# Hybrid transformer block with three attention stages and gated feed-forwards

A Trainium2 kernel in raw Bass, and a series of changes to it. Each change is traced through the code, then its result is given.

`program` records operations in one list per engine; `play` later emits each list with its waits and increments. A token is a semaphore and a count, so a consumer waits for the producer's count, and lists such as `pbfree`, `ptfree` and `pfree` carry the token of a buffer's last reader. Weights stream through `raw` and are split into high and low float32r parts for the matrix multiplies. Three attention stages follow one another: causal with a cumulative bias, differential with two score maps per head, and neighbourhood, each running scores, maximum, exponential, transpose and value product. Stage memory is cut from the area `W`, which is rewound between stages after `fence()` has collected the last tokens.

## The inputs

The reference program's inputs, by name, type and shape:

~~~text
x: float32 [1, 1024, 1024]
norm1_g: float32 [1, 1024]
w_in: float32 [1, 1024, 2312]
b_f: float32 [1, 8]
q_norm_g: float32 [1, 64]
k_norm_g: float32 [1, 64]
conv_dw_w: float32 [1, 31, 256]
conv_dw_b: float32 [1, 256]
conv_ln_g: float32 [1, 256]
conv_ln_b: float32 [1, 256]
conv_pw_w: float32 [1, 256, 256]
pool_w: float32 [1, 4, 64, 64]
pool_scale: float32 [1, 256]
w_out: float32 [1, 1024, 1024]
norm2_g: float32 [1, 1024]
w_up: float32 [1, 1024, 5632]
ffn_dw_w: float32 [1, 3, 5632]
w_down: float32 [1, 2816, 1024]
pre_mix_w_2: float32 [1, 1024]
w_in_2: float32 [1, 1024, 5120]
b_gate_2: float32 [1, 2048]
lambda_q1_2: float32 [1, 64]
lambda_k1_2: float32 [1, 64]
lambda_q2_2: float32 [1, 64]
lambda_k2_2: float32 [1, 64]
subln_w_2: float32 [1, 128]
rpb_2: float32 [1, 8, 15, 31]
w_branch_a_2: float32 [1, 512, 1024]
w_branch_b_2: float32 [1, 512, 1024]
w_out_2: float32 [1, 1024, 1024]
post_mix_w_2: float32 [1, 1024]
pre_ffn_w_2: float32 [1, 1024]
w_gate_2: float32 [1, 1024, 2816]
w_up_2: float32 [1, 1024, 2816]
w_down_2: float32 [1, 2816, 1024]
post_ffn_w_2: float32 [1, 1024]
~~~

## The kernel

This version passes the check below. Parts that the changes do not touch are left out, as marked.

~~~python
from contextlib import ExitStack
import numpy as np
import concourse.bass as bass
from concourse import mybir
F32 = mybir.dt.float32
F32R = mybir.dt.float32r
ALU = mybir.AluOpType
ACT = mybir.ActivationFunctionType
AX = mybir.AxisListType.X
P = 128
S = 1024
NT = 8
EPS = 1e-6
NEG = -1e30
NFF = 22
CH = [(0, 5), (5, 10), (10, 14), (14, 18), (18, 22)]
NU = 6
NRAW = 2
BASE = 16512
TOP = 229344
VEC = {}
_n = 0
# ... lines 23 to 27 left out
NVEC = _n
C_ID, C_MASK, C_ONE, C_BLK, C_INV, C_EPS, C_IW = 0, 128, 256, 384, 386, 418, 419
NCST = 424
WST = {"win": 1024, "wv": 1024, "pw": 256, "poolw": 128, "wout": 1024, "up": 1024, "w2in": 1024,
       "w2v": 1024, "wa": 512, "wb": 512, "w2out": 1024, "gu": 1024, "fg": 64}
class Engine:
    def __init__(self, sem):
        self.sem, self.n, self.ops, self.seen = sem, 0, [], {}
    def wait(self, *toks):
        for t in toks:
            if t is None:
                continue
            if isinstance(t, list):
                self.wait(*t)
                continue
            key = id(t[0])
            if self.seen.get(key, 0) < t[1]:
                self.seen[key] = t[1]
                self.ops.append((0, t[0], t[1]))
    def do(self, fn, *toks, sig=True):
        self.wait(*toks)
        if not sig:
            self.ops.append((1, fn, None))
            return None
        self.n += 1
        self.ops.append((2, fn, self.sem))
        return (self.sem, self.n)
    def dma(self, ds, out, in_, *toks):
        self.wait(*toks)
        out, in_ = [x.bitcast(F32) if x.dtype == F32R else x for x in (out, in_)]
        ds.n += 16
        self.ops.append((3, lambda e: e.dma_start(out, in_), ds.sem))
        return (ds.sem, ds.n)
    def last(self):
        return (self.sem, self.n) if self.n else None
    def play(self, e):
        for kind, a, b in self.ops:
            if kind == 0:
                e.wait_ge(a, b)
            elif kind == 1:
                a(e)
            elif kind == 2:
                a(e).then_inc(b, 1)
            else:
                a(e).then_inc(b, 16)
class DSem:
    def __init__(self, sem):
        self.sem, self.n = sem, 0
    def last(self):
        return (self.sem, self.n) if self.n else None
def program(nc, io, plan):
    ctx = ExitStack()
    nsb = [0]
    def sem(name):
        return ctx.enter_context(nc.semaphore(name))
    class Area:
        def __init__(self, lo, hi):
            self.lo, self.at, self.hi = lo, lo, hi
        def reset(self):
            self.at = self.lo
        def get(self, name, shape, dt=F32):
            size = int(np.prod(shape[1:])) * 4
            nsb[0] += 1
            t = nc.alloc_sbuf_tensor_at(f"{name}_{nsb[0]}", list(shape), dt, offset=self.at)
            self.at += (size + 31) // 32 * 32
            assert self.at <= self.hi, (name, self.at - self.hi)
            return t
# ... lines 95 to 100 left out
    AH = allsb.get("AH", [P, NT, S], F32R)
    AL = allsb.get("AL", [P, NT, S], F32R)
# ... lines 103 to 105 left out
    W = Area(allsb.at, TOP)
    psb = [ctx.enter_context(nc.psum_tensor(f"ps{i}", [P, 2, 512], F32)) for i in range(4)]
    def pair(i):
        return psb[i][:, :, :].rearrange("p a b -> p (a b)")
    def bank(b):
        return psb[b // 2][:, b % 2, :]
    PE, ACTE, DVE, POOL, SP = (Engine(sem(n)) for n in ("s_pe", "s_act", "s_dve", "s_pool", "s_sp"))
# ... lines 113 to 116 left out
    def V(name, i=0, p0=0, p1=P):
        return vec[p0:p1, VEC[name][0] + i:VEC[name][0] + i + 1]
    def mm(out, l, r, start, stop, *toks, sig=False):
        return PE.do(lambda e: e.matmul(out, l, r, start=start, stop=stop), *toks, sig=sig)
    def act(out, in_, f, *toks, **kw):
        return ACTE.do(lambda e: e.activation(out, in_, f, **kw), *toks)
    def tt(out, a, b, op, *toks, eng=None):
        return (eng or DVE).do(lambda e: e.tensor_tensor(out, a, b, op), *toks)
    def stt(out, a, s, b, o0, o1, *toks):
        return DVE.do(lambda e: e.scalar_tensor_tensor(out=out, in0=a, scalar=s, in1=b, op0=o0, op1=o1), *toks)
    def tsc(out, a, s1, s2, o0, o1, *toks, eng=None):
        if s2 is None:
            return (eng or DVE).do(lambda e: e.tensor_scalar(out, a, s1, None, o0), *toks)
        return (eng or DVE).do(lambda e: e.tensor_scalar(out, a, s1, s2, o0, o1), *toks)
    def f(ap):
        return ap.bitcast(F32)
    dcst = DSem(sem("d_cst"))
    cur = {"fence": None}
    def fence():
        cur["fence"] = [e.last() for e in (PE, ACTE, DVE, POOL)] + [d.last() for d in dsems]
# ... lines 137 to 145 left out
        def __init__(self):
            self.i = self.nload = self.nsplit = 0
            self.loadtok, self.splittok, self.donetok = [], [], []
        def _load(self):
            s = self.nload
            name, idx, w = plan[s]
            slot = s % NRAW
            toks = self.splittok[s - NRAW] if s >= NRAW else None
            self.loadtok.append(SP.dma(d_raw[slot], raw[:, slot, 0:w], io["w_" + name][idx, :, 0:w], toks))
            self.nload += 1
        def _split(self):
            s = self.nsplit
            w = plan[s][2]
            slot, r = s % 2, s % NRAW
            done = self.donetok[s - 2] if s >= 2 else None
            th = act(wh[:, slot, 0:w], raw[:, r, 0:w], ACT.Copy, self.loadtok[s], done)
            tl = tt(wl[:, slot, 0:w], raw[:, r, 0:w], f(wh[:, slot, 0:w]), ALU.subtract, th, done)
            self.splittok.append([th, tl])
            self.nsplit += 1
        def get(self, name, idx, w):
            seen.append((name, idx, w))
            if plan is None:
                self.i += 1
                return wh[:, self.i % 2, 0:w], wl[:, self.i % 2, 0:w], None
            s = self.i
            assert plan[s] == (name, idx, w)
            n = len(plan)
            while self.nload < min(n, s + 1):
                self._load()
            while self.nsplit < min(n, s + 2):
                while self.nload < min(n, self.nsplit + 1):
                    self._load()
                self._split()
            while self.nload < min(n, self.nsplit + NRAW):
                self._load()
            self.i += 1
            return wh[:, s % 2, 0:w], wl[:, s % 2, 0:w], self.splittok[s]
        def done(self, tok):
            self.donetok.append(tok)
    st = Stream()
    def gemm(name, idx, hi, lo, toks, nk, pr, m=P):
        h, l, tw = st.get(name, idx, nk * m)
        for half in range(2):
# ... lines 189 to 199 left out
    def free(pr, tok):
        pfree[2 * pr] = pfree[2 * pr + 1] = tok
    Ah = [AH[:, k, :] for k in range(NT)]
    Al = [AL[:, k, :] for k in range(NT)]
    def split(hi, lo, src, tsrc, tfree):
        th = act(hi, src, ACT.Copy, tsrc, tfree)
        return [th, tt(lo, src, f(hi), ALU.subtract, th, tsrc, tfree)]
# ... lines 207 to 209 left out
    sfree = {"scol": None}
    def stat_cols(srcs, rhs, ncol, scale, dest, tsrc):
        out = bank(7)
        for t in range(NT):
            for j, s in enumerate(srcs):
                tk = mm(out[:, t * ncol:t * ncol + ncol], s[:, t * 128:t * 128 + 128], rhs, j == 0,
                        j == len(srcs) - 1, tsrc, pfree[7], sig=(t == NT - 1 and j == len(srcs) - 1))
        w = NT * ncol
        ta = act(scol[:, 0:w], out[:, 0:w], ACT.Sqrt, tk, sfree["scol"], bias=epsc, scale=scale)
        pfree[7] = ta
        tr = DVE.do(lambda e: e.reciprocal(dest, scol[:, 0:w]), ta, sfree.get("dest"))
        sfree["scol"] = tr
        return tr, tk
    def rows(rc, ncol, pr, trc):
        m = P // ncol
        for t in range(NT):
            for c in range(ncol):
                l = rc[:, t * ncol + c:t * ncol + c + 1].to_broadcast([P, m])
                tk = mm(pair(pr)[c * m:c * m + m, t * 128:t * 128 + 128], l, ident, True, True, trc,
                        pfree[2 * pr + t // 4], sig=(t == NT - 1 and c == ncol - 1))
        return tk
# ... lines 231 to 236 left out
        def __init__(self, gname, area):
            self.g = gname
            self.sq = [area.get("sq", [P, S]) for _ in range(2)]
            self.acc = area.get("sqacc", [P, S])
            self.sqf = [cur["fence"], cur["fence"]]
            self.tacc = None
            self.tok = [None] * NT
            self.af = cur["fence"]
# ... lines 245 to 257 left out
        def finish(self, rb, tfree):
            tr, _ = stat_cols([self.acc[:, :]], ones[:, 0:1], 1, 1.0 / 1024, rcols[:, 0:8], self.tacc)
            tk = rows(rcols[:, 0:8], 1, 2, tr)
            t = act(rb[:, :], pair(2), ACT.Copy, tk, tfree)
            free(2, t)
            return t, tr
    RB = W.get("RB", [P, S])
# ... lines 265 to 277 left out
    T = [W.get("T", [P, S]) for _ in range(3)]
    HL = [[W.get("HL", [P, S], F32R) for _ in range(2)] for _ in range(2)]
# ... lines 280 to 289 left out
    def bg(n):
        for _ in range(n):
            if bgq:
                bgq.pop(0)()
    prn = [0]
    def nextpair():
        prn[0] ^= 1
        return prn[0]
# ... lines 298 to 315 left out
        def tap(j, ct=ct):
            w = V("dww", ct * 31 + j)
            src = hp[:, j:j + S]
            if j == 0:
                tconv[ct] = tsc(cacc[ct][:, :], src, w, V("dwb", ct), ALU.mult, ALU.add, tconv[ct], cur["fence"])
            else:
                tconv[ct] = stt(cacc[ct][:, :], src, w, cacc[ct][:, :], ALU.mult, ALU.add, tconv[ct])
            if j == 30:
                hpfree[0] = tconv[ct]
# ... lines 325 to 350 left out
    def qk_first(tag, i, tk, pr, n):
        t = tt(T[n % 2][:, :], pair(pr), RB[:, :], ALU.mult, tk, tRB, fT[n % 2])
        free(pr, t)
        ts = act(T[2][:, :], T[n % 2][:, :], ACT.Square, t, fT[2])
        return t, ts
# ... lines 356 to 403 left out
    def v2_emit(dst, tf, vtok):
        def emit(tok, b, tk):
            vt = T[2][:, (tok % 2) * 512:(tok % 2) * 512 + 512]
            t = act(vt, bank(b), ACT.Copy, tk, trc_cur[0], tf[tok % 2], fT[2], scale=rc8[:, tok:tok + 1])
            pfree[b] = t
            src = vt.rearrange("p (a c d) -> p a c d", a=4, c=2)
            hi = dst[:, tok, :, 0::3, :]
            lo = dst[:, tok, :, 1:3, :]
            th = act(hi, src, ACT.Copy, t, cur["vfence"])
            tl = tt(lo, src, f(hi), ALU.subtract, th, t, cur["vfence"])
            tf[tok % 2] = tl
            vtok[tok] = [th, tl]
# ... lines 416 to 420 left out
    v_proj("wv", 0, (Ah, Al), tA, v2_emit(V2, vf, vtok))
    fT[2] = [x for x in vf if x]
    pr = nextpair()
    tkp = gemm("win", ("p", 0), Ah, Al, tA, 8, pr)
    for half in range(2):
        c = slice(half * 512, half * 512 + 512)
        for j in range(2):
            tk = mm(bank(4 + half), ones, cacc[j][:, c], j == 0, j == 1, tconv[j], pfree[4 + half],
                    sig=(half == 1 and j == 1))
    for j in range(2):
        tm = stt(cacc[j][:, :], pair(2), -1.0 / 256, cacc[j][:, :], ALU.mult, ALU.add, tk)
        tconv[j] = tm
    free(2, tm)
    tq = [act(T[j][:, :], cacc[j][:, :], ACT.Square, tconv[j], fT[j]) for j in range(2)]
    sfree["dest"] = rqfree[0]
    tr, tks = stat_cols([T[0][:, :], T[1][:, :]], ones[:, 0:1], 1, 1.0 / 256, rcols[:, 32:40], tq)
    sfree["dest"] = None
    tk = rows(rcols[:, 32:40], 1, 2, tr)
    tcs = []
    for j in range(2):
        t = tt(cacc[j][:, :], cacc[j][:, :], pair(2), ALU.mult, tk, tconv[j])
        tcs.append(t)
    free(2, tcs)
    fT[0] = fT[1] = tks
    tcs = [act(cacc[j][:, :], cacc[j][:, :], ACT.Silu, tcs[j], bias=V("lnb", j), scale=V("lng", j)) for j in range(2)]
    d = [None, None]
    dT = [T[0], T[1]]
    def pool_tile(i, tk, pr, fr):
        u, v = psrc[0], psrc[1]
        t = tt(u[:, 16:], pair(pr), RB[:, :], ALU.mult, tk, tRB, tz, fr)
        free(pr, t)
        tu = DVE.do(lambda e, o=T[2][:, :]: e.tensor_copy(o, u[:, 16:]), t, fT[2])
        def sh(dst, src, s, t, p0=0):
            return tt(dst[p0:P, 16:], src[p0:P, 16:], src[p0:P, 16 - s:16 + S - s], ALU.add, t)
        w0 = i * 2
        t = sh(v, u, 1, [t, tu])
        if i == 0:
            t = sh(u, v, 2, t, 64)
            res = [(v, 0, 64), (u, 64, 128)]
        else:
            t = sh(u, v, 2, t)
            t = sh(v, u, 4, t)
            t = sh(u, v, 8, t, 64)
            res = [(v, 0, 64), (u, 64, 128)]
        outs = []
        for b, p0, p1 in res:
            t2 = tt(b[p0:p1, 16:32], b[p0:p1, 16:32], cst[p0:p1, C_INV + 16 * i:C_INV + 16 * i + 16], ALU.mult, t)
            t2 = stt(dT[i][p0:p1, :], b[p0:p1, 16:], cst[p0:p1, C_IW + i:C_IW + i + 1], T[2][p0:p1, :],
                     ALU.mult, ALU.subtract, t2, tu, fT[i])
            outs.append(t2)
        fT[2] = outs
        d[i] = outs
        return outs
# ... lines 474 to 476 left out
    pool_tile(1, tk, pr, o)
    afree = PE.last()
    ctok = []
    CH_ = [HL[0][0], HL[1][0]]
    CL_ = [HL[0][1], HL[1][1]]
    for j in range(2):
        ctok.append(split(CH_[j][:, :], CL_[j][:, :], cacc[j][:, :], tcs[j], hlf[j]))
    tMix = [None] * NT
    for n in range(2):
# ... lines 486 to 489 left out
        tMix[4 + n] = split(Ah[4 + n], Al[4 + n], cacc[n][:, :], t, afree)
    pfr = PE.last()
    for n in range(2):
        t = split(CH_[n][:, :], CL_[n][:, :], dT[n][:, :], d[n], pfr)
        pr = nextpair()
        tk = gemm("poolw", n, [CH_[n][:, :]], [CL_[n][:, :]], [t], 1, pr)
        t = act(cacc[n][:, :], pair(pr), ACT.Copy, tk, tMix[4 + n], scale=V("psc", n))
        free(pr, t)
        tMix[6 + n] = split(Ah[6 + n], Al[6 + n], cacc[n][:, :], t, afree)
# ... lines 499 to 504 left out
    PB = [W.get("PB", [P, S]) for _ in range(3)]
    PT = [[W.get("PT", [P, 8, 256], F32R) for _ in range(2)] for _ in range(2)]
    nck = [W.get("nck", [P, S])]
    YT = [W.get("YT", [P, S]) for _ in range(1)]
# ... lines 509 to 516 left out
    def load_stack(buf, hd, tq, tk_, free_tok):
        T_, r = hd // 2, 64 * (hd % 2)
        rr = slice(r, r + 64)
        q, kh, kl = stk[buf]
        lst = [(q[0:64, :], io["s_" + tq][T_, 0, rr, :]), (q[64:128, :], io["s_" + tq][T_, 1, rr, :]),
               (kh[0:64, :], io["s_" + tk_][T_, 0, rr, :]), (kh[64:128, :], io["s_" + tk_][T_, 0, rr, :]),
               (kl[0:64, :], io["s_" + tk_][T_, 1, rr, :]), (kl[64:128, :], io["s_" + tk_][T_, 1, rr, :])]
        for o_, i_ in lst:
            t = SP.dma(d_stk[buf], o_, i_, spill[(tq, T_)], spill[(tk_, T_)], free_tok)
        return t
    def scores(buf, q0, k0, kn, pb, ts, mask=False):
        q, kh, kl = stk[buf]
        ql = q[:, q0:q0 + 128]
        for c in range(0, kn, 512):
            w = min(512, kn - c)
            b = 2 * pb + c // 512
            out = bank(b)[:, 0:w]
            last = c + w == kn
            mm(out, ql, kh[:, k0 + c:k0 + c + w], True, False, ts, pfree[b])
            tk = mm(out, ql, kl[:, k0 + c:k0 + c + w], False, not (last and mask), sig=last and not mask)
            if last and mask:
                tk = mm(bank(b)[:, w - 128:w], idR[:, :], maskR[:, :], False, True, tid, sig=True)
        return tk
    def addmax(p, pr, kn, tab, ttab, mx, tk, pf):
        t = DVE.do(lambda e: e.tensor_tensor_reduce(out=p[:, 0:kn], in0=pair(pr)[:, 0:kn], in1=tab, scale=1.0,
                                                    scalar=-3.0e38, op0=ALU.add, op1=ALU.max, accum_out=mx),
                   tk, ttab, pf)
        free(pr, t)
        return t
    tbf = [cur["fence"], cur["fence"]]
    tbn = [0]
    def to_pt(p, nb, pth, ptl, q0, tp, ptf):
        toks = []
        for c in range(0, nb, 4):
# ... lines 551 to 566 left out
    def fold_head(b, w, odd, ytile, cols, tk, tyf, otf):
        i = obn[0] % len(otmp)
        obn[0] += 1
        ot = otmp[i]
        a, c = (64, 0) if odd else (0, 64)
        t1 = act(ot[a:a + 64, 0:w], bank(b)[c:c + 64, 0:w], ACT.Copy, tk, otf[i])
        t2 = tt(ytile[a:a + 64, cols], bank(b)[a:a + 64, 0:w], ot[a:a + 64, 0:w], ALU.add, t1, tyf)
        otf[i] = t2
        pfree[b] = t2
        return t2
    otf = [cur["fence"], cur["fence"]]
    H = 8
# ... lines 579 to 583 left out
    st_tok[0] = load_stack(0, 0, "q", "k", stkfree[0])
    units = [(h, i) for h in range(H) for i in range(NT)]
    info = {}
    pbfree = [cur["fence"]] * 3
    ptfree = [cur["fence"]] * 2
# ... lines 589 to 591 left out
    def head_setup(h):
        b = h % 2
        if h + 1 < H:
            st_tok[h + 1] = load_stack((h + 1) % 2, h + 1, "q", "k", stkfree[(h + 1) % 2])
        t = tsc(sel[b][:, :], ones[0:8, :], ident[0:8, h:h + 1], -1.0, ALU.mult, ALU.mult, self_free[b])
        for half in range(2):
            tk = mm(bank(6 + half), sel[b][:, :], cum2[:, half * 512:half * 512 + 512], True, True, t, tcc,
                    pfree[6 + half], sig=half == 1)
        self_free[b] = tk
        nk_tok[h] = act(nck[0][:, :], pair(3), ACT.Copy, tk, nckfree[0])
        free(3, nk_tok[h])
    def do_S(u):
        h, i = units[u]
        if i == 0:
            head_setup(h)
        kn = (i + 1) * 128
        pr = u % 2
        tk = scores(h % 2, i * 128, 0, kn, pr, st_tok[h], mask=True)
        if i == NT - 1:
            stkfree[h % 2] = tk
        p = PB[u % 3]
        m = mxc[:, (u % 3) * 4:(u % 3) * 4 + 4]
        t = addmax(p, pr, kn, nck[0][:, 0:kn], nk_tok[h], m[:, 0:1], tk, pbfree[u % 3])
        if i == NT - 1:
            nckfree[0] = t
        cq = ccol[:, i * 8 + h:i * 8 + h + 1]
        t = tt(m[:, 1:2], m[:, 0:1], cq, ALU.add, t, tccol)
        t = tt(m[:, 1:2], cq, m[:, 1:2], ALU.subtract, t)
        te = act(p[:, 0:kn], p[:, 0:kn], ACT.Exp, t, bias=m[:, 1:2], scale=1.0, accum_out=m[:, 2:3])
        tr = DVE.do(lambda e: e.reciprocal(m[:, 3:4], m[:, 2:3]), te)
        tp = tsc(p[:, 0:kn], p[:, 0:kn], m[:, 3:4], None, ALU.mult, None, te, tr, eng=POOL)
        info[u] = tp
    def do_T(u):
        h, i = units[u]
        g = (u // 2) % 2
        toks, tk = to_pt(PB[u % 3], i + 1, PT[g][0], PT[g][1], (i % 2) * 128, info[u], ptfree[g])
        pbfree[u % 3] = tk
        info[("pt", u)] = toks
    def do_PV(u):
        h, i = units[u]
        g = (u // 2) % 2
        b = 6 + obank[0] % 2
        obank[0] += 1
        tks = info[("pt", u)] + info[("pt", u - 1)]
        vl = V2[:, :, h // 2, 2 * (h % 2):2 * (h % 2) + 2, :]
        for kb in range(i + 1):
            c0 = 0 if kb < i else 128
            out = bank(b)[:, c0:256]
            l = vl[:, kb, :, :]
            mm(out, l, PT[g][0][:, kb, c0:256], kb == 0, False, tks, vtok[kb], pfree[b])
            tk = mm(out, l, PT[g][1][:, kb, c0:256], False, kb == i, sig=kb == i)
        ptfree[g] = tk
        t = fold_head(b, 256, h % 2, YT[0], slice((i - 1) * 128, (i + 1) * 128), tk, yfree[0], otf)
        ytok.append(t)
        if h % 2 == 1 and i == NT - 1:
            tl = h // 2
            tMix[tl] = split(Ah[tl], Al[tl], YT[0][:, :], list(ytok), afree)
            yfree[0] = tMix[tl]
            ytok.clear()
    do_S(0)
    do_S(1)
    for u in range(len(units)):
        if u + 2 < len(units):
            do_S(u + 2)
        do_T(u)
        if u >= 2 and u % 2 == 0:
            do_PV(u - 1)
    do_PV(len(units) - 1)
    fence()
    W.reset()
    RB = W.get("RB", [P, S])
    XR = W.get("XR", [P, NT, S])
    mark = W.at
    xin = [W.get("xin", [P, S]) for _ in range(2)]
    nsq = [W.get("sq", [P, S]) for _ in range(2)]
    nacc = W.get("sqacc", [P, S])
    class LateNorm(Norm):
        def __init__(self, gname, sq, acc):
            self.g, self.sq, self.acc = gname, sq, acc
            self.sqf = [cur["fence"], cur["fence"]]
            self.tacc = None
            self.tok = [None] * NT
        def square(self, k, x, tx):
            j = k % 2
            if self.tacc is None:
                self.tacc = act(self.acc[:, :], x, ACT.Square, tx, cur["fence"])
            else:
                ts = act(self.sq[j][:, :], x, ACT.Square, tx, self.sqf[j])
                self.tacc = tt(self.acc[:, :], self.acc[:, :], self.sq[j][:, :], ALU.add, ts, self.tacc, eng=POOL)
                self.sqf[j] = self.tacc
            return self.tacc
        def into(self, k, x, tx, fr):
            g = V(self.g, k)
            th = act(Ah[k], x, ACT.Copy, tx, fr, scale=g)
            tl = stt(Al[k], x, g, f(Ah[k]), ALU.mult, ALU.subtract, th, tx, fr)
            self.tok[k] = [th, tl]
            return self.tok[k]
# ... lines 689 to 691 left out
    for n in range(NT):
        tl = SP.dma(d_ld[n % 2], xin[n % 2][:, :], io["xT"][n, :, :], xf[n % 2])
        pr = nextpair()
        tk = gemm("wout", n, Ah, Al, tMix, 8, pr)
# ... lines 696 to 699 left out
        nm.square(n, XR[:, n, :], t)
    afree = PE.last()
    for n in range(NT):
        nm.into(n, XR[:, n, :], tX[n], afree)
    tRB, trc = nm.finish(RB, cur["fence"])
    tA = nm.tok
    fence()
    W.at = mark
    UH = W.get("UH", [P, NU, S], F32R)
    UL = W.get("UL", [P, NU, S], F32R)
# ... lines 710 to 734 left out
    def down(name, c, evac):
        j0, j1 = CH[c]
        sl = [j % NU for j in range(j0, j1)]
        for n in range(NT):
            pr = nextpair()
            tk = gemm(name, (c, n), [UH[:, s, :] for s in sl], [UL[:, s, :] for s in sl],
                      [utok[j] for j in range(j0, j1)], j1 - j0, pr)
            evac(c, n, pr, tk)
        for s in sl:
            uf[s] = tk
    def ffn(upf, name, evac):
        nxt = 0
        for c, (j0, j1) in enumerate(CH):
            while nxt < j1:
                upf(nxt)
                nxt += 1
            if nxt < NFF:
                upf(nxt)
                nxt += 1
            down(name, c, evac)
    tXR = list(tX)
    late = {}
    def evac1(c, n, pr, tk):
        t = tt(XR[:, n, :], pair(pr), XR[:, n, :], ALU.add, tk, tXR[n])
        free(pr, t)
        tXR[n] = t
    ffn(up_tile, "down", evac1)
    fence()
    W.at = mark
    x2sp = []
    nm = LateNorm("pre", [W.get("sq", [P, S]) for _ in range(2)], W.get("sqacc", [P, S]))
    for n in range(NT):
        nm.into(n, XR[:, n, :], tXR[n], cur["fence"])
        nm.square(n, XR[:, n, :], tXR[n])
        x2sp.append(SP.dma(d_sp[n % 4], io["s_x"][n, :, :], XR[:, n, :], tXR[n], d_sp[n % 4].last()))
    tRB, trc = nm.finish(RB, cur["fence"])
    tA = nm.tok
    fence()
    W.at = W.lo + 4096
    VB2 = W.get("VB2", [P, NT, 4, 4, 64], F32R)
    T = [W.get("T", [P, S]) for _ in range(3)]
    HL = [[W.get("HL", [P, S], F32R) for _ in range(2)] for _ in range(2)]
    VAH = W.get("VAH", [P, NT, 512], F32R)
    fT = [cur["fence"]] * 3
    hlf = [cur["fence"], cur["fence"]]
    tgate = [None] * 16
    for n in range(16):
        pr = nextpair()
        tk = gemm("w2in", ("g", n), Ah, Al, tA, 8, pr)
        i = n % 3
        t = tt(T[i][:, :], pair(pr), RB[:, :], ALU.mult, tk, tRB, fT[i])
        free(pr, t)
        t = act(T[i][:, :], T[i][:, :], ACT.Sigmoid, t, bias=V("bg", n))
        fT[i] = tgate[n] = POOL.dma(d_pl[i], io["s_g"][n, :, :], T[i][:, :], t)
    n = 0
    for tag in ("qa", "ka", "qb", "kb"):
        for i in range(4):
            pr = nextpair()
            tk = gemm("w2in", (tag, i), Ah, Al, tA, 8, pr)
            b = n % 2
            sc = 0.125 if tag[0] == "q" else 1.0
            t = stt(T[b][:, :], pair(pr), sc, RB[:, :], ALU.mult, ALU.mult, tk, tRB, fT[b])
            free(pr, t)
            t2 = split(HL[b][0][:, :], HL[b][1][:, :], T[b][:, :], t, hlf[b])
            fT[b] = t2
            POOL.dma(d_pl[b], io["s_" + tag][i, 0, :, :], HL[b][0][:, :], t2)
            hlf[b] = POOL.dma(d_pl[b], io["s_" + tag][i, 1, :, :], HL[b][1][:, :])
            spill[(tag, i)] = hlf[b]
            n += 1
    vbtok = [None] * NT
    trc_cur[0] = trc
    vf = [[fT[2]], [fT[2]]]
    cur["vfence"] = cur["fence"]
    v_proj("w2v", "b", (Ah, Al), tA, v2_emit(VB2, vf, vbtok))
    vb_sp = POOL.dma(d_pl[2], io["s_vb"], VB2[:, :, :, :, :].rearrange("p a b c d -> p (a b c d)"), vbtok, d_pl[2].last())
    vatok = [None] * NT
    vaf = [vf[0], vf[1]]
    VAL = VB2[:, :, :, :, :].rearrange("p a b c d -> p a (b c d)")[:, 0:4, :].rearrange("p a (x y) -> p (a x) y", x=2)
    def va_emit(tok, b, tk):
        vt = T[2][:, (tok % 2) * 512:(tok % 2) * 512 + 512]
        t = act(vt, bank(b), ACT.Copy, tk, trc, vaf[tok % 2], scale=rc8[:, tok:tok + 1])
        pfree[b] = t
        th = act(VAH[:, tok, :], vt, ACT.Copy, t, cur["fence"])
        tl = tt(VAL[:, tok, :], vt, f(VAH[:, tok, :]), ALU.subtract, th, t, vb_sp)
        vaf[tok % 2] = tl
        vatok[tok] = [th, tl]
# ... lines 821 to 824 left out
    for i in range(2):
        a, b_ = lv[:, 128 * i:128 * i + 64], lv[:, 128 * i + 64:128 * i + 128]
        tl_.append(DVE.do(lambda e, a=a, b_=b_, i=i: e.tensor_tensor_reduce(
            out=T[0][:, 64 * i:64 * i + 64], in0=a, in1=b_, scale=1.0, scalar=0.0, op0=ALU.mult, op1=ALU.add,
            accum_out=lt[:, i:i + 1]), fT[0]))
    t = act(lt[:, 2:4], lt[:, 0:2], ACT.Exp, tl_)
    t = tt(lt[:, 4:5], lt[:, 3:4], lt[:, 2:3], ALU.subtract, t)
    tlam = tsc(lt[:, 5:6], lt[:, 4:5], -(0.8 - 0.6), None, ALU.add, None, t)
    nlam = lt[:, 5:6]
    fence()
    afree = PE.last()
    gap = Area(W.lo + 4096 + 16384, W.lo + 4096 + 32768 + 7 * 4096)
    tail = Area(gap.hi + 16384, TOP)
    YT = [Area(W.lo, W.lo + 4096).get("YT", [P, S])]
    PB = [gap.get("PB", [P, S]) for _ in range(4)]
    tabA = gap.get("tab", [P, 1920])
    stk = [[a_.get("stk", [P, S], F32R) for _ in range(3)] for a_ in (gap, tail)]
    PTs = [tail.get("PT", [P, 8, 256], F32R) for _ in range(2)]
    tab = [tabA]
    stkfree = [cur["fence"], cur["fence"]]
    tabfree = cur["fence"]
    pbfree = [cur["fence"]] * 4
    ptfree = [cur["fence"]]
    yfree = [cur["fence"]]
    st_tok = [None] * 8
    tb_tok = [None] * 4
    st_tok[0] = load_stack(0, 0, "qa", "ka", stkfree[0])
    st_tok[1] = load_stack(1, 1, "qa", "ka", stkfree[1])
    tb_tok[0] = SP.dma(d_tab[0], tab[0][:, :], io["alibi"][0, :, :], tabfree)
    units = [(h, i) for h in range(4) for i in range(NT)]
    info.clear()
    tMix = [None] * NT
    ytok = []
    def do_S2(u):
        h, i = units[u]
        toks = []
        for c in range(2):
            tk = scores(c, i * 128, 0, S, c, st_tok[2 * h + c])
            q = (u % 2) * 2 + c
            p = PB[q]
            m = mxc[:, 4 * q:4 * q + 4]
            t = addmax(p, c, S, tab[0][:, 896 - 128 * i:896 - 128 * i + S], tb_tok[h], m[:, 0:1], tk, pbfree[q])
            if i == NT - 1:
                st_tok_free(c, h, tk)
            t = tsc(m[:, 1:2], m[:, 0:1], -1.0, None, ALU.mult, None, t)
            te = act(p[:, :], p[:, :], ACT.Exp, t, bias=m[:, 1:2], scale=1.0, accum_out=m[:, 2:3])
            tr = DVE.do(lambda e, m=m: e.reciprocal(m[:, 3:4], m[:, 2:3]), te)
            if c == 1:
                tr = tt(m[:, 3:4], m[:, 3:4], nlam, ALU.mult, tr, tlam)
                tp = tsc(p[:, :], p[:, :], m[:, 3:4], None, ALU.mult, None, te, tr, eng=POOL)
                toks.append(tp)
            else:
                m0 = m
                toks += [te, tr]
        if i == NT - 1 and h + 1 < 4:
            tb_tok[h + 1] = SP.dma(d_tab[0], tab[0][:, :], io["alibi"][h + 1, :, :], t_last_addmax())
        info[u] = (toks, m0)
    def st_tok_free(c, h, tk):
        if h + 1 < 4:
            st_tok[2 * (h + 1) + c] = load_stack(c, 2 * (h + 1) + c, "qa", "ka", tk)
    def t_last_addmax():
        return DVE.last()
    def do_C2(u):
        q = (u % 2) * 2
        toks, m0 = info[u]
        t = stt(PB[q][:, :], PB[q][:, :], m0[:, 3:4], PB[q + 1][:, :], ALU.mult, ALU.add, toks)
        pbfree[q + 1] = t
        info[("c", u)] = t
    def do_T2(u):
        h, i = units[u]
        q = (u % 2) * 2
        toks, tk = to_pt(PB[q], 8, PTs[0], PTs[1], (i % 2) * 128, info[("c", u)], ptfree[0])
        pbfree[q] = tk
        info[("pt", u)] = toks
    def do_PV2(u):
        h, i = units[u]
        b = 6 + obank[0] % 2
        obank[0] += 1
        tks = info[("pt", u)] + info[("pt", u - 1)]
        out = bank(b)[:, 0:256]
        for kb in range(8):
            vh_, vl_ = VAH[:, kb, h * 128:h * 128 + 128], VAL[:, kb, h * 128:h * 128 + 128]
            mm(out, vh_, PTs[0][:, kb, :], kb == 0, False, tks, vatok[kb], pfree[b])
            mm(out, vh_, PTs[1][:, kb, :], False, False)
            tk = mm(out, vl_, PTs[0][:, kb, :], False, kb == 7, sig=kb == 7)
        ptfree[0] = tk
        t = act(YT[0][:, (i - 1) * 128:(i + 1) * 128], out, ACT.Copy, tk, yfree[0])
        pfree[b] = t
        ytok.append(t)
        if i == NT - 1:
            yfree[0] = SP.dma(d_ld[0], io["s_ya"][h, :, :], YT[0][:, :], list(ytok), d_ld[0].last())
            ya_sp.append(yfree[0])
            ytok.clear()
    ya_sp = []
    do_S2(0)
    for u in range(len(units)):
        do_C2(u)
        if u + 1 < len(units):
            do_S2(u + 1)
        do_T2(u)
        if u % 2 == 1:
            do_PV2(u)
    fence()
    W.reset()
    VB2b = W.get("VB2b", [P, NT, 4, 4, 64], F32R)
    stk = [[W.get("stk", [P, S], F32R) for _ in range(3)] for _ in range(2)]
    PB = [W.get("PB", [P, 640]) for _ in range(3)]
    PT = [[W.get("PT", [P, 5, 128], F32R) for _ in range(2)] for _ in range(2)]
    tab = [W.get("tab", [P, 1664]) for _ in range(2)]
    YT = [W.get("YT", [P, S])]
    otmp = [W.get("otmp", [P, 256]) for _ in range(2)]
    ysq = [W.get("ysq", [P, S]) for _ in range(2)]
    tvb = SP.dma(d_ld[1], VB2b[:, :, :, :, :].rearrange("p a b c d -> p (a b c d)"), io["s_vb"], vb_sp, cur["fence"])
    otf = [cur["fence"], cur["fence"]]
    stkfree = [cur["fence"], cur["fence"]]
    tabfree = [cur["fence"], cur["fence"]]
    pbfree = [cur["fence"]] * 3
# ... lines 942 to 944 left out
    st_tok = [None] * 8
    tb_tok = [None] * 8
    info.clear()
    units = [(h, j) for h in range(8) for j in range(8)]
    def head_load(h):
        b = h % 2
        st_tok[h] = load_stack(b, h, "qb", "kb", stkfree[b])
        tb_tok[h] = SP.dma(d_tab[b], tab[b][:, :], io["na"][h, :, :], tabfree[b])
    head_load(0)
    def na_geo(j):
        if j < 2:
            return 0, 4, (7 - 2 * j) * 64
        if j > 5:
            return 4, 4, (8 - 2 * j + 7) * 64
        return j - 2, 5, 1024
    def do_S3(u):
        h, j = units[u]
        if j == 0 and h + 1 < 8:
            head_load(h + 1)
        kb0, nb, c0 = na_geo(j)
        kn = nb * 128
        pr = u % 2
        tk = scores(h % 2, j * 128, kb0 * 128, kn, pr, st_tok[h])
        p = PB[u % 3]
        m = mxc[:, (u % 3) * 4:(u % 3) * 4 + 4]
        t = addmax(p, pr, kn, tab[h % 2][:, c0:c0 + kn], tb_tok[h], m[:, 0:1], tk, pbfree[u % 3])
        if j == 7:
            stkfree[h % 2] = tk
            tabfree[h % 2] = t
        t = tsc(m[:, 1:2], m[:, 0:1], -1.0, None, ALU.mult, None, t)
        te = act(p[:, 0:kn], p[:, 0:kn], ACT.Exp, t, bias=m[:, 1:2], scale=1.0, accum_out=m[:, 2:3])
        tr = DVE.do(lambda e: e.reciprocal(m[:, 3:4], m[:, 2:3]), te)
        info[u] = tsc(p[:, 0:kn], p[:, 0:kn], m[:, 3:4], None, ALU.mult, None, te, tr, eng=POOL)
    def do_T3(u):
        h, j = units[u]
        g = u % 2
        nb = na_geo(j)[1]
        toks, tk = to_pt(PB[u % 3], nb, PT[g][0], PT[g][1], 0, info[u], ptfree[g])
        pbfree[u % 3] = tk
        info[("pt", u)] = toks
    def do_PV3(u):
        h, j = units[u]
        g = u % 2
        kb0, nb, _ = na_geo(j)
        b = 6 + obank[0] % 2
        obank[0] += 1
        vl = VB2b[:, :, h // 2, 2 * (h % 2):2 * (h % 2) + 2, :]
        out = bank(b)[:, 0:128]
        for k in range(nb):
            l = vl[:, kb0 + k, :, :]
            mm(out, l, PT[g][0][:, k, :], k == 0, False, info[("pt", u)], tvb, pfree[b])
            tk = mm(out, l, PT[g][1][:, k, :], False, k == nb - 1, sig=k == nb - 1)
        ptfree[g] = tk
        t = fold_head(b, 128, h % 2, YT[0], slice(j * 128, j * 128 + 128), tk, yfree[0], otf)
        ytok.append(t)
        if h % 2 == 1 and j == 7:
            tl = 4 + h // 2
            tMix[tl] = split(Ah[tl], Al[tl], YT[0][:, :], list(ytok), afree)
            yfree[0] = tMix[tl]
            ytok.clear()
    do_S3(0)
    do_S3(1)
    for u in range(64):
        if u + 2 < 64:
            do_S3(u + 2)
        do_T3(u)
        if u >= 1:
            do_PV3(u - 1)
    do_PV3(63)
    yl = [ysq[0], YT[0]]
    yf = [cur["fence"], yfree[0]]
    sqf = cur["fence"]
    for h in range(4):
        y = yl[h % 2]
        t = SP.dma(d_ld[2 + h % 2], y[:, :], io["s_ya"][h, :, :], ya_sp[h], yf[h % 2])
        ts = act(ysq[1][:, :], y[:, :], ACT.Square, t, sqf)
        tr, sqf = stat_cols([ysq[1][:, :]], ones[:, 0:1], 1, 1.0 / 128, rcols[:, 48 + 8 * h:56 + 8 * h], ts)
        tk = rows(rcols[:, 48 + 8 * h:56 + 8 * h], 1, 2, tr)
        t = stt(y[:, :], y[:, :], V("sub"), pair(2), ALU.mult, ALU.mult, tk, t, ts)
        free(2, t)
        t = tsc(y[:, :], y[:, :], float(1.0 - (0.8 - 0.6)), None, ALU.mult, None, t)
        tMix[h] = split(Ah[h], Al[h], y[:, :], t, afree)
        yf[h % 2] = tMix[h]
    fence()
    W.reset()
    MH = W.get("MH", [P, NT, S], F32R)
    ML = W.get("ML", [P, NT, S], F32R)
    mark = W.at
    ga = [W.get("ga", [P, S]) for _ in range(4)]
    gf = [cur["fence"]] * 4
    tM = [None] * NT
    for n in range(NT):
        i = 2 * (n % 2)
        t1 = SP.dma(d_ld[i], ga[i][:, :], io["s_g"][n, :, :], tgate[n], gf[i])
        t2 = SP.dma(d_ld[i + 1], ga[i + 1][:, :], io["s_g"][8 + n, :, :], tgate[8 + n], gf[i + 1])
        pa = nextpair()
        tk = gemm("wa", n, Ah[0:4], Al[0:4], tMix[0:4], 4, pa)
        t = tt(ga[i][:, :], pair(pa), ga[i][:, :], ALU.mult, tk, t1)
        free(pa, t)
        pb_ = nextpair()
# ... lines 1045 to 1051 left out
    fence()
    W.at = mark
    sq = [W.get("sq", [P, S]) for _ in range(2)]
    acc = W.get("sqacc", [P, S])
    OT = [W.get("OT", [P, S]) for _ in range(8)]
# ... lines 1057 to 1060 left out
    for n in range(NT):
# ... lines 1062 to 1066 left out
        nmo.square(n, OT[n][:, :], t)
    mfree = PE.last()
    W3 = Area(W.lo, mark)
    RB = W3.get("RB", [P, S])
    RB2 = W3.get("RB2", [P, S])
# ... lines 1072 to 1075 left out
    fence()
    nm = LateNorm("preff", sq2, acc2)
    xif = [mfree, mfree]
    x3sp = []
    for n in range(NT):
        t1 = SP.dma(d_ld[n % 2], xi[n % 2][:, :], io["s_x"][n, :, :], x2sp[n], xif[n % 2])
        t = stt(OT[n][:, :], OT[n][:, :], V("post", n), RB2[:, :], ALU.mult, ALU.mult, tRB2, tO[n], cur["fence"])
        t = tt(OT[n][:, :], OT[n][:, :], xi[n % 2][:, :], ALU.add, t, t1)
        xif[n % 2] = t
        nm.square(n, OT[n][:, :], t)
        nm.into(n, OT[n][:, :], t, mfree)
        x3sp.append(SP.dma(d_sp[n % 4], io["s_x3"][n, :, :], OT[n][:, :], t, d_sp[n % 4].last()))
    tRB, trc = nm.finish(RB, cur["fence"])
    tA = nm.tok
    fence()
    W.at = W.lo + 4096
    UH = W.get("UH", [P, NU, S], F32R)
    UL = W.get("UL", [P, NU, S], F32R)
    YA = W.get("YA", [P, NT, S])
    mark = W.at
    cv = [W.get("cv", [P, S]) for _ in range(3)]
    uf = [cur["fence"]] * NU
    utok = [None] * NFF
    cvf = [cur["fence"]] * 3
    def up2(j):
        b = j % 2
        pr = nextpair()
        tk = gemm("gu", ("g", j), Ah, Al, tA, 8, pr)
        t = tt(cv[b][:, :], pair(pr), RB[:, :], ALU.mult, tk, tRB, cvf[b])
        free(pr, t)
        tg = act(cv[b][:, :], cv[b][:, :], ACT.Silu, t)
        pr = nextpair()
        tk = gemm("gu", ("u", j), Ah, Al, tA, 8, pr)
        t = tt(cv[2][:, :], pair(pr), RB[:, :], ALU.mult, tk, tRB, cvf[2])
        free(pr, t)
        t = tt(cv[2][:, :], cv[2][:, :], cv[b][:, :], ALU.mult, t, tg)
# ... lines 1112 to 1116 left out
    def evac2(c, n, pr, tk):
        if c == 0:
            t = act(YA[:, n, :], pair(pr), ACT.Copy, tk, cur["fence"])
        else:
            t = tt(YA[:, n, :], pair(pr), YA[:, n, :], ALU.add, tk, tY[n])
        free(pr, t)
        tY[n] = t
    ffn(up2, "down2", evac2)
    fence()
    W4 = Area(W.lo, mark)
    RB2 = W4.get("RB2", [P, S])
    sq = [W4.get("sq", [P, S]) for _ in range(2)]
    acc = W4.get("sqacc", [P, S])
    xi = [W4.get("xi", [P, S]) for _ in range(4)]
    nmo = LateNorm("postff", sq, acc)
    tx = [SP.dma(d_ld[n], xi[n][:, :], io["s_x3"][n, :, :], x3sp[n], cur["fence"]) for n in range(4)]
    for n in range(NT):
        nmo.square(n, YA[:, n, :], tY[n])
    tRB2, _ = nmo.finish(RB2, cur["fence"])
    outs = []
    for n in range(NT):
# ... lines 1138 to 1140 left out
        if n < 4:
            tx.append(SP.dma(d_ld[n], xi[n][:, :], io["s_x3"][n + 4, :, :], x3sp[n + 4], t))
    SP.wait([d.last() for d in dsems])
    return ctx, (SP, ACTE, DVE, POOL, PE), seen
def build(nc, aps, out):
    io = dict(aps)
    io["out"] = out
    def scratch(name, shape, dt=F32):
        return nc.dram_tensor(name, list(shape), dt, kind="Internal").ap()
# ... lines 1150 to 1157 left out
def kernel(**inputs):
# ... lines 1159 to 1162 left out
    for _ in range(2):
        nc = bacc.Bacc("TRN2", target_bir_lowering=False, num_devices=1)
        aps = {}
        for name, a in arrays.items():
            ap = nc.dram_tensor("in_" + name, a.shape, mybir.dt.from_np(a.dtype), kind="ExternalInput").ap()
# ... lines 1168 to 1170 left out
        out = nc.dram_tensor("out_0", (NT, P, S), F32, kind="ExternalOutput").ap()
# ... lines 1172 to 1188 left out
STAGE_AT = {}
class Stages:
    def __init__(self, ap, at):
        self.ap, self.at = ap, at
    def __getitem__(self, key):
        return self.ap[(self.at[key[0]],) + tuple(key[1:])]
# ... lines 1195 to 1210 left out
    def cols(w, n, m=128):
        return w[:, n * m:n * m + m]
# ... lines 1213 to 1234 left out
    def down(name, w):
        stages(name, [((c, n), w[j0 * P:j1 * P, n * P:n * P + P]) for c, (j0, j1) in enumerate(CH) for n in range(NT)])
# ... lines 1237 to 1251 left out
    def put(name, arr):
        at, k = VEC[name]
        v[:arr.shape[0], at:at + k] = arr
    def tiles(x):
        return x.reshape(-1, P).T
# ... lines 1257 to 1317 left out
~~~

## The check

Each version is built for the chip and then run in the instruction-level simulator with its race detector on. The run must end, and the outputs must be finite and agree with the reference within bounds. A version can fail by a data race (a PSUM bank conflict among them), a semaphore race, a deadlock, NaN or inf, wrong values, a read of memory that it has not written, or a refusal by the build. The simulator fills memory that was never written with NaN and refuses most reads of bytes that still belong to an earlier tile.

## Change 1, to the kernel above

~~~diff
--- before.py
+++ after.py
@@ -617,10 +617,15 @@
         cq = ccol[:, i * 8 + h:i * 8 + h + 1]
         t = tt(m[:, 1:2], m[:, 0:1], cq, ALU.add, t, tccol)
         t = tt(m[:, 1:2], cq, m[:, 1:2], ALU.subtract, t)
-        te = act(p[:, 0:kn], p[:, 0:kn], ACT.Exp, t, bias=m[:, 1:2], scale=1.0, accum_out=m[:, 2:3])
+        info[("s", u)] = (p[:, 0:kn], m, t)
+    def do_E(u):
+        p, m, t = info[("s", u)]
+        info[("e", u)] = act(p, p, ACT.Exp, t, bias=m[:, 1:2], scale=1.0, accum_out=m[:, 2:3])
+    def do_N(u):
+        p, m, _ = info[("s", u)]
+        te = info[("e", u)]
         tr = DVE.do(lambda e: e.reciprocal(m[:, 3:4], m[:, 2:3]), te)
-        tp = tsc(p[:, 0:kn], p[:, 0:kn], m[:, 3:4], None, ALU.mult, None, te, tr, eng=POOL)
-        info[u] = tp
+        info[u] = tsc(p, p, m[:, 3:4], None, ALU.mult, None, te, tr, eng=POOL)
     def do_T(u):
         h, i = units[u]
         g = (u // 2) % 2
@@ -648,14 +653,19 @@
             tMix[tl] = split(Ah[tl], Al[tl], YT[0][:, :], list(ytok), afree)
             yfree[0] = tMix[tl]
             ytok.clear()
-    do_S(0)
-    do_S(1)
+    for u in (0, 1):
+        do_S(u)
+        do_E(u)
+        do_N(u)
     for u in range(len(units)):
         if u + 2 < len(units):
             do_S(u + 2)
-        do_T(u)
         if u >= 2 and u % 2 == 0:
             do_PV(u - 1)
+        do_T(u)
+        if u + 2 < len(units):
+            do_E(u + 2)
+            do_N(u + 2)
     do_PV(len(units) - 1)
     fence()
     W.reset()
@@ -866,24 +876,26 @@
             t = addmax(p, c, S, tab[0][:, 896 - 128 * i:896 - 128 * i + S], tb_tok[h], m[:, 0:1], tk, pbfree[q])
             if i == NT - 1:
                 st_tok_free(c, h, tk)
+                if c == 1 and h + 1 < 4:
+                    tb_tok[h + 1] = SP.dma(d_tab[0], tab[0][:, :], io["alibi"][h + 1, :, :], t)
             t = tsc(m[:, 1:2], m[:, 0:1], -1.0, None, ALU.mult, None, t)
-            te = act(p[:, :], p[:, :], ACT.Exp, t, bias=m[:, 1:2], scale=1.0, accum_out=m[:, 2:3])
-            tr = DVE.do(lambda e, m=m: e.reciprocal(m[:, 3:4], m[:, 2:3]), te)
-            if c == 1:
-                tr = tt(m[:, 3:4], m[:, 3:4], nlam, ALU.mult, tr, tlam)
-                tp = tsc(p[:, :], p[:, :], m[:, 3:4], None, ALU.mult, None, te, tr, eng=POOL)
-                toks.append(tp)
-            else:
-                m0 = m
-                toks += [te, tr]
-        if i == NT - 1 and h + 1 < 4:
-            tb_tok[h + 1] = SP.dma(d_tab[0], tab[0][:, :], io["alibi"][h + 1, :, :], t_last_addmax())
-        info[u] = (toks, m0)
+            info[("s", u, c)] = (p, m, t)
+    def do_E2(u):
+        for c in range(2):
+            p, m, t = info[("s", u, c)]
+            info[("e", u, c)] = act(p[:, :], p[:, :], ACT.Exp, t, bias=m[:, 1:2], scale=1.0, accum_out=m[:, 2:3])
+    def do_N2(u):
+        p, m, _ = info[("s", u, 1)]
+        m0 = info[("s", u, 0)][1]
+        t0, t1 = info[("e", u, 0)], info[("e", u, 1)]
+        tr0 = DVE.do(lambda e: e.reciprocal(m0[:, 3:4], m0[:, 2:3]), t0)
+        tr = DVE.do(lambda e: e.reciprocal(m[:, 3:4], m[:, 2:3]), t1)
+        tr = tt(m[:, 3:4], m[:, 3:4], nlam, ALU.mult, tr, tlam)
+        tp = tsc(p[:, :], p[:, :], m[:, 3:4], None, ALU.mult, None, t1, tr, eng=POOL)
+        info[u] = ([t0, tr0, tp], m0)
     def st_tok_free(c, h, tk):
         if h + 1 < 4:
             st_tok[2 * (h + 1) + c] = load_stack(c, 2 * (h + 1) + c, "qa", "ka", tk)
-    def t_last_addmax():
-        return DVE.last()
     def do_C2(u):
         q = (u % 2) * 2
         toks, m0 = info[u]
@@ -917,13 +929,19 @@
             ytok.clear()
     ya_sp = []
     do_S2(0)
+    do_E2(0)
+    do_N2(0)
     for u in range(len(units)):
-        do_C2(u)
         if u + 1 < len(units):
             do_S2(u + 1)
+        if u >= 2 and u % 2 == 0:
+            do_PV2(u - 1)
+        do_C2(u)
         do_T2(u)
-        if u % 2 == 1:
-            do_PV2(u)
+        if u + 1 < len(units):
+            do_E2(u + 1)
+            do_N2(u + 1)
+    do_PV2(len(units) - 1)
     fence()
     W.reset()
     VB2b = W.get("VB2b", [P, NT, 4, 4, 64], F32R)
@@ -972,9 +990,7 @@
             stkfree[h % 2] = tk
             tabfree[h % 2] = t
         t = tsc(m[:, 1:2], m[:, 0:1], -1.0, None, ALU.mult, None, t)
-        te = act(p[:, 0:kn], p[:, 0:kn], ACT.Exp, t, bias=m[:, 1:2], scale=1.0, accum_out=m[:, 2:3])
-        tr = DVE.do(lambda e: e.reciprocal(m[:, 3:4], m[:, 2:3]), te)
-        info[u] = tsc(p[:, 0:kn], p[:, 0:kn], m[:, 3:4], None, ALU.mult, None, te, tr, eng=POOL)
+        info[("s", u)] = (p[:, 0:kn], m, t)
     def do_T3(u):
         h, j = units[u]
         g = u % 2
@@ -1002,14 +1018,19 @@
             tMix[tl] = split(Ah[tl], Al[tl], YT[0][:, :], list(ytok), afree)
             yfree[0] = tMix[tl]
             ytok.clear()
-    do_S3(0)
-    do_S3(1)
+    for u in (0, 1):
+        do_S3(u)
+        do_E(u)
+        do_N(u)
     for u in range(64):
         if u + 2 < 64:
             do_S3(u + 2)
-        do_T3(u)
         if u >= 1:
             do_PV3(u - 1)
+        do_T3(u)
+        if u + 2 < 64:
+            do_E(u + 2)
+            do_N(u + 2)
     do_PV3(63)
     yl = [ysq[0], YT[0]]
     yf = [cur["fence"], yfree[0]]
~~~

The change splits the exponential and normalisation out of `do_S`, `do_S2` and `do_S3` into separate functions issued after the transposes, and issues each PV step before the next transpose. Two things are to be checked: whether each `PB`, `mxc` and `PT` slot is rewritten only after its last reader, and whether the token that the `tab[0]` reload waits on covers both `addmax` reads.

In the first stage `do_S(u + 2)` writes `PB[(u + 2) % 3]` and the matching `mxc` columns behind `pbfree[(u + 2) % 3]`. `do_T(u - 1)` set that entry one iteration earlier, from transposes handed `info[u - 1]`, the Pool scaling that waits for the Exp. For even `u` from 4 on, `do_T(u)` rewrites the `PT` pair that `do_PV(u - 3)` read at iteration `u - 2`, and it is handed the `ptfree[g]` which that call set. In the second stage `do_S2(u + 1)` reuses slots released by `do_C2(u - 1)` and `do_T2(u - 1)`. For even `u` from 2 on, `do_PV2(u - 1)` is issued before `do_T2(u)`, which waits on its `ptfree[0]`. In the third, `do_T3(u)` waits for `do_PV3(u - 2)`. Every slot's last reader is waited for, and every token was made earlier in the recording, so no wait closes a circle.

At `c == 1`, `t` is still the second `addmax` when the reload of `tab[0]` takes it. VectorE had waited on the first `addmax` for the `tsc` into `m[:, 1:2]`, recorded before the second. One count therefore covers both reads.

Verdict: it passes the check.

Result: the version passed the check.

## Change 2, to the kernel above

~~~diff
--- before.py
+++ after.py
@@ -1088,7 +1088,8 @@
     tRB, trc = nm.finish(RB, cur["fence"])
     tA = nm.tok
     fence()
-    W.at = W.lo + 4096
+    W.reset()
+    RB = W.get("RB", [P, S])
     UH = W.get("UH", [P, NU, S], F32R)
     UL = W.get("UL", [P, NU, S], F32R)
     YA = W.get("YA", [P, NT, S])
~~~

The change replaces `W.at = W.lo + 4096` before the last feed-forward with a reset of `W` and a new allocation of `RB`. Two things are to be checked: whether the `RB` that `up2` reads is a tensor whose bytes were written as its own, by `nm.finish` or later, and whether `UH`, `UL` and `YA` keep the addresses they had.

`tRB, trc = nm.finish(RB, cur["fence"])` runs while `RB` names the tensor from `W3.get("RB", [P, S])`, and its `act(rb[:, :], pair(2), ...)` writes that tensor. `W3` is `Area(W.lo, mark)`, so it sits at `W.lo`. The new `RB = W.get("RB", [P, S])` follows, and `get` calls `nc.alloc_sbuf_tensor_at` again: a second tensor at `W.lo`, which no printed line writes. `up2` evaluates `RB[:, :]` when it is called, after the rebinding. At `j = 0`, `t = tt(cv[b][:, :], pair(pr), RB[:, :], ...)` reads the new tensor while its 4096 bytes per partition still belong to the one that `finish` filled. The simulator refuses that read.

The addresses do agree. One `RB` takes 1024 x 4 = 4096 bytes, a multiple of 32, so `UH` again starts at `W.lo + 4096`, and `UL` and `YA` follow as they did. The wait on `tRB` is also kept. On a chip the same bytes would hold the right row factors; only the simulator's ownership rule is broken.

Verdict: it reads memory that it has not written, or goes out of bounds.

Result: the version read memory that it had not written, or went out of bounds.

~~~text
RuntimeError: Attempt to read data for sbuf tensor RB_132_180 (id: 137) accessed memory that's potentially conflicting with
  - RB_125_173 (line 91, 
~~~

## Change 3, to the kernel above

~~~diff
--- before.py
+++ after.py
@@ -770,7 +770,8 @@
     tRB, trc = nm.finish(RB, cur["fence"])
     tA = nm.tok
     fence()
-    W.at = W.lo + 4096
+    W.reset()
+    RB = W.get("RB", [P, S])
     VB2 = W.get("VB2", [P, NT, 4, 4, 64], F32R)
     T = [W.get("T", [P, S]) for _ in range(3)]
     HL = [[W.get("HL", [P, S], F32R) for _ in range(2)] for _ in range(2)]
@@ -785,7 +786,7 @@
         t = tt(T[i][:, :], pair(pr), RB[:, :], ALU.mult, tk, tRB, fT[i])
         free(pr, t)
         t = act(T[i][:, :], T[i][:, :], ACT.Sigmoid, t, bias=V("bg", n))
-        fT[i] = tgate[n] = POOL.dma(d_pl[i], io["s_g"][n, :, :], T[i][:, :], t)
+        fT[i] = tgate[n] = POOL.dma(d_sp[i], io["s_g"][n, :, :], T[i][:, :], t)
     n = 0
     for tag in ("qa", "ka", "qb", "kb"):
         for i in range(4):
~~~

The change resets `W` and allocates `RB` anew before the `w2in` projections, and moves the `s_g` spills from `d_pl[i]` to `d_sp[i]`. Two things are checked here: whether each `d_sp[i]` count reached implies that the spill it stands for has landed, and whether the `RB` read after the reset is a tensor whose bytes were written as its own.

Ahead of these spills each `d_sp[i]` used here receives two `s_x` stores, `n = i` and `n = i + 4`, the second behind `d_sp[n % 4].last()`. Spill `n` of `s_g` waits for its Sigmoid, which waits for the `tt` into `T[i]`, which waits on `fT[i]`, the token of spill `n - 3` or, for the first three, the fence, which collects `d.last()` for every entry of `dsems`. So the six spills on `d_sp[0]` and the five on each of `d_sp[1]` and `d_sp[2]` go one at a time. A token's count is the sum of all increments issued on its semaphore so far, 16 per transfer, so with the transfers going one at a time it cannot be reached with one missing.

`nm.finish(RB, cur["fence"])` wrote the `RB` that was cut at `W.lo` for the `wout` stage. After `W.reset()`, `get` allocates a second tensor at `W.lo`, and no printed line writes it. At `n = 0`, ahead of the first spill, `t = tt(T[i][:, :], pair(pr), RB[:, :], ...)` reads it while the bytes belong to the older tensor, and the simulator refuses. A chip would find the same values there.

Verdict: it reads memory that it has not written, or goes out of bounds.

Result: the version read memory that it had not written, or went out of bounds.

~~~text
RuntimeError: Attempt to read data for sbuf tensor RB_64_112 (id: 69) accessed memory that's potentially conflicting with
  - RB_49_97 (line 91, 
~~~
